# A change to a kernel

A Trainium2 kernel in raw Bass. Each change is traced through the code before it is run; then its result is given, and at the end why.

## The inputs

From the reference program:

~~~python
D_MODEL = 1024
BATCH = 1
SEQ = 256
DEPTH = 2
GRID_W = 64
CTX_LEN = 256
WIN_H = 8
WIN_W = 16
HD_A = 64
H_A = D_MODEL // 2 // HD_A
H_B = 4
DV_B = D_MODEL // 2 // H_B
DK_B = DV_B // 2
MLSTM_CHUNK = 64
HD_C = 128
H_C = D_MODEL // HD_C
KV_C = max(H_C // 4, 1)
Q_BLOCK = 128
ROPE_THETA = 10000.0
N_EXPERTS = 16
N_GROUPS = 4
EXP_PER_GROUP = N_EXPERTS // N_GROUPS
TOP_K = 2
D_FF_EXPERT = D_MODEL // 2
N_EVEN = (DEPTH + 1) // 2
N_ODD = DEPTH // 2
D_MIX = H_A * HD_A + H_B * DV_B
SIZES_EVEN = (H_A * HD_A, H_A * HD_A, H_A * HD_A,
              H_B * DK_B, H_B * DK_B, H_B * DV_B, H_B * DV_B, 4 * H_B)
D_IN_EVEN = sum(SIZES_EVEN)
SIZES_ODD = (H_C * HD_C, KV_C * HD_C, KV_C * HD_C)
D_IN_ODD = sum(SIZES_ODD)
EPS = 1e-6
NEG_BIG = -1e30
N_HEADS = 8
HEAD_DIM = 128
N_KV_HEADS = 2
ROPE_FRACTION_DIV = 4
ROPE_THETA_2 = 500000.0
IDX_HEADS = 8
IDX_DIM = 64
TOPK_MAX = 256
CONF_WIDTH = D_MODEL
CONF_KERNEL = 31
SC_WIDTH = D_MODEL
SC_KERNEL = 3
FFN_DIM = 2816
def setup_inputs(seed=0):
    out = dict(first_inputs(seed))
    for name, value in second_inputs(seed + 1).items():
        if name != "x":
            out[name + "_2"] = value
    return out
def setup_inputs(seed=0):
    import zlib
    import numpy as np
    out = dict(_drawn_inputs(seed))
    spreads = {}
    factors = {'na_q_norm_g': 8.0,
     'na_k_norm_g': 7.615,
     'na_rpb': 8.0,
     'gqa_q_norm_g': 5.25,
     'gqa_k_norm_g': 5.199,
     'q_norm_g_2': 5.98,
     'k_norm_g_2': 5.862,
     'conf_conv_b_2': 4.98,
     'conf_ln_b_2': 8.0,
     'ffn_conv_b_2': 4.958}
    for name, (base, spread) in spreads.items():
        noise = np.random.default_rng([zlib.crc32(name.encode()), seed]).standard_normal(out[name].shape)
        drawn = base * np.exp(spread * noise) if base else spread * noise
        out[name] = __import__('jax').numpy.asarray(drawn.astype(out[name].dtype))
    for name, factor in factors.items():
        out[name] = (out[name] * factor).astype(out[name].dtype)
    return out
~~~

## The kernel

This version passes the check below. Parts that the changes do not touch are left out, as marked.

~~~python
from contextlib import ExitStack
import numpy as np
import concourse.bass as bass
from concourse import mybir
F32 = mybir.dt.float32
BF16 = mybir.dt.bfloat16
ALU = mybir.AluOpType
ACT = mybir.ActivationFunctionType
AX = mybir.AxisListType.X
P = 128
D = 1024
KT = D // P
RING = 3
COLS = 512
# ... lines 15 to 28 left out
H_C, KV_C, HD_C = 8, 2, 128
# ... lines 30 to 44 left out
def build(nc, A, out):
    ctx = ExitStack()
    serial = [0]
    def sb(stack, name, shape, dt=F32):
        serial[0] += 1
        return stack.enter_context(nc.sbuf_tensor(name, shape, dt))
    def signal(name):
        return Signal(ctx.enter_context(nc.semaphore(name)))
    bank = [ctx.enter_context(nc.psum_tensor(f"bank{i}", [P, COLS], F32)) for i in range(8)]
    ring = [sb(ctx, f"ring{i}", [P, KT * COLS]) for i in range(RING)]
# ... lines 55 to 85 left out
            def _(eng):
                if before:
                    eng.wait_ge(stage_done.sem, before)
                fn(eng)
                eng.drain()
                eng.sem_inc(stage_done.sem, 1)
# ... lines 92 to 103 left out
    def stream(parts):
        n0 = chunks[0]
        @block.sync
        def _(sp):
            for j, pieces in enumerate(parts):
                n = n0 + j
                if n >= RING:
                    used, value = used_at[n - RING]
                    sp.wait_ge(used.sem, value)
                for off, src in pieces:
                    k, w = src.shape[1], src.shape[2]
                    if len(pieces) == 1:
                        dst = chunk(n)[:, 0:k * w].rearrange("p (k n) -> p k n", k=k)
                    else:
                        dst = chunk(n)[:, :].rearrange("p (k n) -> p k n", k=KT)[:, 0:k, off:off + w]
                    sp.dma_start(dst, src).then_inc(chunk_landed[n % RING].sem, 16)
                    chunk_landed[n % RING].n += 16
                landed_at[n] = chunk_landed[n % RING].n
        chunks[0] += len(parts)
        return n0
# ... lines 124 to 140 left out
    g_gain = sb(ctx, "g_gain", [P, 2, HD_C])
    g_rope = sb(ctx, "g_rope", [P, LT, 2, HD_C // 2])
# ... lines 143 to 148 left out
    st = Stage()
    @st.scalar
    def _(act):
        load(act, cond_landed, [(cond[:, :, :], A["cond"]), (cond_of[:, :], A["cond_of"])])
        load(act, x_landed, [(x[:, CT:CT + LT, :], A["x"][0].rearrange("(m p) d -> p m d", p=P)),
                             (x[:, 0:CT, :], A["ctx"][0].rearrange("(m p) d -> p m d", p=P))])
        load(act, params_landed,
             [(gcols[:, :, 0, :], A["norm_mix_cols"].rearrange("l p k -> p l k")),
              (gcols[:, :, 1, :], A["norm_ffn_cols"].rearrange("l p k -> p l k")),
              (bcols[:, :, :], A["ada_b_cols"].rearrange("l p k -> p l k")),
              (router_w[:, :, :], rows(A["router_w"])),
              (router_b[:, :], A["router_b"].unsqueeze(0).to_broadcast([P, N_EXP])),
              (na_gain[:, 0:1], A["na_q_gain"]), (na_gain[:, 1:2], A["na_k_gain"]), (na_window[:, :], A["window"]),
              (ml_gb[:, :], A["mlstm_gate_b"].to_broadcast([P, 16])),
              (g_gain[:, 0, :], A["gqa_q_norm_g"].to_broadcast([P, HD_C])),
              (g_gain[:, 1, :], A["gqa_k_norm_g"].to_broadcast([P, HD_C])),
              (g_rope[:, :, :, :], A["rope_grid"])])
    @st.gpsimd
    def _(pool):
        pool.memset(silu_c[:, :, :], 0.0)
        pool.memset(ident[:, :], 0.0)
        pool.memset(ones[:, :], 1.0)
        pool.memset(eps_col[:, :], EPS)
        pool.drain()
        pool.affine_select(out=ident[:, :], in_=ident[:, :], compare_op=ALU.not_equal, fill=1.0,
                           base=0, pattern=[[-1, P]], channel_multiplier=1)
    st.end()
    def normalise(tiles, xn):
        on_scalar, on_vector = normalise_programs(tiles, xn)
        st = Stage()
        st.scalar(on_scalar)
        st.vector(on_vector)
        st.end()
    def normalise_programs(tiles, xn):
        a0 = act_out.n
        def on_scalar(act):
            for i, m in enumerate(tiles):
                act.activation(xn[:, i, :], x[:, m, :], ACT.Square, accum_out=stats[:, 0, i:i + 1])
            act.drain()
            act.activation(stats[:, 1, 0:len(tiles)], stats[:, 0, 0:len(tiles)], ACT.Sqrt,
                           scale=1.0 / D, bias=eps_col[:, :]).then_inc(act_out.sem, 1)
        def on_vector(dve):
            dve.wait_ge(act_out.sem, a0 + 1)
            dve.reciprocal(stats[:, 2, 0:len(tiles)], stats[:, 1, 0:len(tiles)])
            dve.drain()
            for i, m in enumerate(tiles):
                dve.tensor_scalar(xn[:, i, :], x[:, m, :], stats[:, 2, i:i + 1], None, ALU.mult)
        act_out.n = a0 + 1
        return on_scalar, on_vector
    def turn(src, dst, n_tok, n_feat, mods=None):
        st = Stage()
        f0, a0 = bank_full.n, bank_free_act.n
        @st.tensor
        def _(pe):
            for k in range(n_feat):
                if k >= 8:
                    pe.wait_ge(bank_free_act.sem, a0 + k - 7)
                for i in range(n_tok):
                    mm = pe.transpose(bank[k % 8][:, i * P:(i + 1) * P], src(i, k), ident[:, :])
                mm.then_inc(bank_full.sem, 1)
        @st.scalar
        def _(act):
            for k in range(n_feat):
                act.wait_ge(bank_full.sem, f0 + k + 1)
                if mods is None:
                    a = act.activation(dst(k), bank[k % 8][:, 0:n_tok * P], ACT.Copy)
                else:
                    for lo, hi, scale, shift in mods(k):
                        a = act.activation(dst(k)[:, lo:hi], bank[k % 8][:, lo:hi], ACT.Identity,
                                           scale=scale, bias=shift)
                a.then_inc(bank_free_act.sem, 1)
# ... lines 220 to 222 left out
    def linear(lhs, tiles, parts, evac, on="vector", side=None, accumulate=None, lead=None):
# ... lines 224 to 232 left out
        stream([pieces for _, _, pieces in parts])
        st = Stage()
# ... lines 235 to 237 left out
        def _(pe):
            for c, (k_tiles, w, _) in enumerate(parts):
                arrived(pe, n0 + c)
                wt = chunk(n0 + c)[:, 0:k_tiles * w].rearrange("p (k n) -> p k n", k=k_tiles)
                for i, m in enumerate(tiles):
# ... lines 243 to 254 left out
        def reader(eng):
            if lead:
                lead(eng)
            for c in range(len(parts) // g):
                for i, m in enumerate(tiles):
# ... lines 260 to 273 left out
    def head_norm(views, d, tmp):
        on_vector, on_scalar = head_norm_programs(views, d, tmp)
        st = Stage()
        st.vector(on_vector)
        st.scalar(on_scalar)
        st.end()
    def head_norm_programs(views, d, tmp):
        n = [v.shape[1] for v in views]
        at = [sum(n[:j]) for j in range(len(n))]
        total = sum(n)
        a0, d0 = act_out.n, dve_out.n
        def on_vector(dve):
            for j, v in enumerate(views):
                sq = tmp[:, j % 2, 0:n[j] * d].rearrange("p (n d) -> p n d", d=d)
                dve.tensor_tensor(sq, v, v, ALU.mult)
                dve.drain()
                red = dve.tensor_reduce(stats[:, 0, at[j]:at[j] + n[j]], sq, AX, ALU.add)
            red.then_inc(dve_out.sem, 1)
            dve.wait_ge(act_out.sem, a0 + 1)
            dve.reciprocal(stats[:, 2, 0:total], stats[:, 1, 0:total])
            dve.drain()
            for j, v in enumerate(views):
                r = stats[:, 2, at[j]:at[j] + n[j]].unsqueeze(2).to_broadcast([P, n[j], d])
                dve.tensor_tensor(v, v, r, ALU.mult)
        def on_scalar(act):
            act.wait_ge(dve_out.sem, d0 + 1)
            act.activation(stats[:, 1, 0:total], stats[:, 0, 0:total], ACT.Sqrt,
                           scale=1.0 / d, bias=eps_col[:, :]).then_inc(act_out.sem, 1)
        act_out.n += 1
        dve_out.n += 1
        return on_vector, on_scalar
    def attend(units, probs, probsT, col):
        st = Stage()
# ... lines 307 to 311 left out
        def _(pe):
            for s in range(n + 2):
# ... lines 314 to 329 left out
                if s >= 2:
# ... lines 331 to 335 left out
                    for j, v in enumerate(vs):
# ... lines 337 to 340 left out
        def _(dve):
            for s in range(n + 2):
                if s < n:
                    dve.wait_ge(scores_ready.sem, s0 + s + 1)
                    dve.tensor_reduce(col[:, 1, s % 4:s % 4 + 1], S[s % 2][:, 0:units[s][1]], AX, ALU.max)
                    dve.drain()
                    dve.tensor_scalar(col[:, 0, s % 4:s % 4 + 1], col[:, 1, s % 4:s % 4 + 1], -1.0, None,
                                      ALU.mult).then_inc(max_ready.sem, 1)
                if 1 <= s <= n:
                    u = s - 1
                    dve.wait_ge(turned_ready.sem, t0 + u + 1)
                    dve.reciprocal(col[:, 3, u % 4:u % 4 + 1], col[:, 2, u % 4:u % 4 + 1])
                    if u >= 2:
                        dve.wait_ge(pv_ready.sem, v0 + u - 1)
                    dve.tensor_copy(probsT[:, u % 2, 0:units[u][1]],
                                    T[u % 2][:, 0:units[u][1]]).then_inc(probsT_ready.sem, 1)
        @st.scalar
        def _(act):
            for s in range(n + 2):
                if s < n:
                    act.wait_ge(max_ready.sem, m0 + s + 1)
                    if s >= 2:
                        act.wait_ge(turned_ready.sem, t0 + s - 1)
                    act.activation(probs[:, s % 2, 0:units[s][1]], S[s % 2][:, 0:units[s][1]], ACT.Exp,
                                   bias=col[:, 0, s % 4:s % 4 + 1],
                                   accum_out=col[:, 2, s % 4:s % 4 + 1]).then_inc(probs_ready.sem, 1)
                if s >= 2:
                    u = s - 2
                    act.wait_ge(probsT_ready.sem, pt0 + u + 1)
                    act.wait_ge(pv_ready.sem, v0 + u + 1)
                    dst = units[u][3]
                    act.activation(dst, O[u % 2][:, 0:dst.shape[1]], ACT.Copy,
                                   scale=col[:, 3, u % 4:u % 4 + 1]).then_inc(head_stored.sem, 1)
# ... lines 374 to 380 left out
    class Modulation:
        def __init__(self, todo, part, gates, rows_banks, sums_banks):
            self.todo, self.part, self.gates = todo, part, gates
# ... lines 384 to 393 left out
        def stream(self, f0, f1):
            for f in range(f0, f1):
                l, c = self.todo[f]
                self.number.append(chunks[0])
                used_at[chunks[0]] = (Signal(ada_rows.sem), self.r0 + f + 1)
                stream([[(0, rows(A["ada_w"][l])[:, :, c * COLS:(c + 1) * COLS])]])
        def product(self, pe, f):
            n = len(self.rows_banks)
            if f >= n:
                pe.wait_ge(ada_copied.sem, self.r0 + f - n + 1)
            if f and self.rows_banks == self.sums_banks:
                pe.wait_ge(ada_kept.sem, self.s0 + self.first[f])
            arrived(pe, self.number[f])
            wt = chunk(self.number[f])[:, :].rearrange("p (k n) -> p k n", k=KT)
            for k in range(KT):
                g = 32 * (k % 4)
                mm = pe.matmul(bank[self.rows_banks[f % n]][g:g + 32, :], silu_c[:, k, :], wt[:, k, :], start=(k < 4),
                               stop=(k >= 4))
            mm.then_inc(ada_rows.sem, 1)
        def sums(self, f):
            return range(self.first[f + 1] - self.first[f])
        def add_up(self, pe, f, conds):
            l, c = self.todo[f]
            pe.wait_ge(ada_copied.sem, self.r0 + f + 1)
            rows_of = self.part[f % len(self.part)]
# ... lines 419 to 430 left out
        def copy(self, act, f):
            act.wait_ge(ada_rows.sem, self.r0 + f + 1)
            if f >= len(self.part):
                act.wait_ge(ada_summed.sem, self.s0 + self.first[f - len(self.part) + 1])
            act.activation(self.part[f % len(self.part)], bank[self.rows_banks[f % len(self.rows_banks)]][:, :], ACT.Copy)\
                .then_inc(ada_copied.sem, 1)
        def keep(self, dve, f, conds):
            l, c = self.todo[f]
            v, gate = mod_kind[c // 2]
            for cond in conds:
# ... lines 441 to 443 left out
                if gate:
                    g = self.gates[l][:, v, cond, c % 2 * COLS:(c % 2 + 1) * COLS]
# ... lines 446 to 456 left out
    def begin():
        with ExitStack() as mem:
            xn = sb(mem, "xn_first", [P, 4, D])
            part = sb(mem, "ada_part_first", [P, 2, COLS])
            on_scalar, on_vector = normalise_programs(list(range(4)), xn)
            first = Modulation([(0, c) for c in range(4)], [part[:, b, :] for b in range(2)], None, [6], [7])
            first.stream(0, 4)
            st = Stage()
            @st.scalar
            def _(act):
                act.wait_ge(cond_landed.sem, cond_landed.n)
                act.activation(silu_c[:, :, 0:2], cond[:, :, :], ACT.Silu).then_inc(silu_ready.sem, 1)
                act.wait_ge(x_landed.sem, x_landed.n)
                on_scalar(act)
                for f in range(4):
                    first.copy(act, f)
            @st.vector
            def _(dve):
                on_vector(dve)
                dve.wait_ge(params_landed.sem, params_landed.n)
                for f in range(4):
                    first.keep(dve, f, [0])
            @st.tensor
            def _(pe):
                pe.wait_ge(silu_ready.sem, 1)
                for f in range(5):
                    if f < 4:
                        first.product(pe, f)
                    if f:
                        first.add_up(pe, f - 1, [0])
# ... lines 487 to 504 left out
    def project_out(o, w, tiles, gateb, g):
        turn(lambda i, k: o[:, i, k * P:(k + 1) * P], lambda k: hT[:, k, 0:len(tiles) * P], len(tiles), KT)
        with ExitStack() as mem:
            tmp = sb(mem, f"po{serial[0]}", [P, 2, COLS])
            def evac(eng, c, i, b):
                m, cols = tiles[i], slice(c * COLS, (c + 1) * COLS)
                t = tmp[:, i % 2, :]
# ... lines 512 to 517 left out
            linear(lambda c, m, k: hT[:, k, tiles.index(m) * P:(tiles.index(m) + 1) * P], tiles,
                   [(KT, COLS, [(0, rows(w)[:, :, c * COLS:(c + 1) * COLS])]) for c in range(D // COLS)], evac)
    def moe(l, tiles, gateb):
# ... lines 521 to 525 left out
        def sem(name):
            return ctx.enter_context(nc.semaphore(f"{name}{l}"))
        with ExitStack() as mem:
# ... lines 529 to 539 left out
            turn(lambda i, k: hT[:, (k % 2) * 4 + i, (k // 2) * P:(k // 2 + 1) * P],
                 lambda k: h_tok[:, k // 2, (k % 2) * COLS:(k % 2 + 1) * COLS], 4, 2 * nt)
# ... lines 542 to 576 left out
            place = {what: j for j, what in enumerate(order)}
# ... lines 578 to 585 left out
            def _(sp):
# ... lines 587 to 594 left out
                with sp.Fori(0, n_passes(sp)) as p:
                    for j, (which, e) in enumerate(order):
# ... lines 597 to 609 left out
            def _(pe):
# ... lines 611 to 644 left out
                def down(p, e):
# ... lines 646 to 648 left out
                    for half in range(2):
                        pe.wait_ge(ye_ready, p * 32 + (2 * e + half + 1))
                        for k in range(4):
                            mm = pe.matmul(bank[5 + half][0:SLOTS, :], hidT[:, k, :],
                                           w[:, k, half * COLS:(half + 1) * COLS], start=(k == 0), stop=(k == 3))
# ... lines 654 to 697 left out
            def _(act):
                def finish(p, e):
                    act.wait_ge(y_stored[e % 2], p * 128 + (16 * (e // 2) + ahead_of_stores))
                    for half in range(2):
                        act.wait_ge(down_done, p * 32 + (2 * e + half + 5))
                        act.activation(ye[:, e % 2, half * COLS:(half + 1) * COLS], bank[5 + half][0:SLOTS, :],
# ... lines 704 to 723 left out
            def _(dve):
# ... lines 725 to 730 left out
                with dve.Fori(0, n_passes(dve)) as p:
# ... lines 732 to 756 left out
                    for i, m in enumerate(tiles):
# ... lines 758 to 770 left out
    def route(l, mem, rank, wgt, first, mine, iota, passes, nt, keep_rows):
# ... lines 772 to 780 left out
        before = sb(mem, f"r_before{l}", [P, P])
# ... lines 782 to 785 left out
        st = Stage()
        @st.gpsimd
        def _(pool):
            pool.iota(prio[:, :], pattern=[[-1, N_EXP]], base=N_EXP, channel_multiplier=0,
                      allow_small_or_imprecise_dtypes=True)
            pool.iota(iota[:, :], pattern=[[1, P]], base=0, channel_multiplier=0,
                      allow_small_or_imprecise_dtypes=True)
            pool.iota(base[:, :], pattern=[[SLOTS, N_EXP]], base=0, channel_multiplier=0,
                      allow_small_or_imprecise_dtypes=True)
            pool.iota(token[:, :], pattern=[[P, nt]], base=0, channel_multiplier=1,
                      allow_small_or_imprecise_dtypes=True)
            pool.affine_select(out=before[:, :], in_=ones[:, :], compare_op=ALU.is_gt, fill=0.0,
                               base=0, pattern=[[1, P]], channel_multiplier=-1)
        @st.tensor
        def _(pe):
            for m in range(nt):
                for k in range(KT):
                    mm = pe.matmul(bank[m][:, 0:N_EXP], hT[:, k, m * P:(m + 1) * P], router_w[:, k, :],
                                   start=(k == 0), stop=(k == KT - 1))
            mm.then_inc(bank_full.sem, 1)
        @st.scalar
        def _(act):
            keep_rows(act)
            act.wait_ge(bank_full.sem, f0 + 1)
            for m in range(nt):
                act.activation(sc[:, m, :], bank[m][:, 0:N_EXP], ACT.Sigmoid)
        bank_full.n += 1
        st.end()
        st = Stage()
        @st.vector
        def _(dve):
# ... lines 817 to 831 left out
            for j, (a, b) in enumerate([(0, 1), (0, 2), (0, 3), (1, 2), (1, 3), (2, 3)]):
# ... lines 833 to 856 left out
            for c, h in enumerate((hot, hot2)):
# ... lines 858 to 869 left out
        st = Stage()
        f0 = bank_full.n
        @st.tensor
        def _(pe):
            for m in range(nt):
                for b in range(m + 1):
                    mm = pe.matmul(bank[0][:, m * N_EXP:(m + 1) * N_EXP], before[:, :] if b == m else ones[:, :],
                                   sel[:, b, :], start=(b == 0), stop=(b == m))
            for m in range(nt):
                mm = pe.matmul(bank[1][:, 0:N_EXP], ones[:, :], sel[:, m, :], start=(m == 0), stop=(m == nt - 1))
            mm.then_inc(bank_full.sem, 1)
        @st.vector
        def _(dve):
            dve.wait_ge(bank_full.sem, f0 + 1)
            pos = bank[0][:, 0:nt * N_EXP].rearrange("p (m e) -> p m e", m=nt)
            for c, h in enumerate((hot, hot2)):
# ... lines 886 to 891 left out
            for c, h in enumerate((hot, hot2)):
# ... lines 893 to 907 left out
    def even_mixer(gates):
        with ExitStack() as outer:
            early = sb(outer, "e_early", [P, 4 * H_B * (DV_B + 1) + 4 * H_B * DV_B])
            wo_landed = signal("wo_landed")
            heads_and_attention(gates, early, wo_landed)
            project_even(gates, early, wo_landed)
    def heads_and_attention(gates, early, wo_landed):
        with ExitStack() as mem:
# ... lines 916 to 940 left out
            part = e_t
# ... lines 942 to 946 left out
            def sig(name):
                return ctx.enter_context(nc.semaphore(f"e_{name}"))
# ... lines 949 to 971 left out
            pieces = {"g": (16, [(0, w[:, :, MG:MG + 16])]), "qk": (COLS, [(0, w[:, :, MQ:MQ + COLS])]),
                      "v": (COLS, [(0, w[:, :, MV:MV + COLS])]), "o": (COLS, [(0, w[:, :, MO:MO + COLS])])}
            for p in range(4):
                pieces[f"p{p}"] = (384, [(P * j, w[:, :, a + P * p:a + P * (p + 1)]) for j, a in enumerate((AQ, AK, AV))])
# ... lines 976 to 978 left out
            for qr in range(ROWS):
                b = qr % 2
                for h in range(H_A):
                    at = h * n_r * n_c + (7 - qr) * n_c + 15 - 63
                    src = bass.AP(tensor=rpb.tensor, offset=at, ap=[[1, GRID_W], [n_c, ROWS], [1, GRID_W]])
                    dst = bias[64 * b:64 * b + 64, qr // 2, h, :].rearrange("p (r c) -> p r c", c=GRID_W)
                    loads.append((dst, src))
            loads += [(gates[0][:, g, s, :], A["ada_b"][0:1, p * D:(p + 1) * D].to_broadcast([P, D]))
                      for g, p in enumerate((2, 5)) for s in range(2)]
            loads += [(gates[1][:, g, 0, :], A["ada_b"][1:2, p * D:(p + 1) * D].to_broadcast([P, D]))
                      for g, p in enumerate((2, 5))]
            allocated = stage_done.n
            number = {}
            def take(name):
                number[name] = chunks[0]
                used_at[chunks[0]] = (Signal(dense_full), 4 * names.index(name) + 4)
                stream([pieces[name][1]])
# ... lines 996 to 998 left out
            def _(sp):
                sp.wait_ge(stage_done.sem, allocated)
                load(sp, bias_landed, loads)
            for name in names[3:6]:
                take(name)
            rest = Modulation([(0, c) for c in range(4, 12)], [part[:, b, :] for b in range(2)], gates, [7], [7])
            rest.stream(0, 1)
            take("p2")
            rest.stream(1, 2)
            take("p3")
            @block.sync
            def _(sp):
                sp.wait_ge(val_full, 8)
                sp.wait_ge(hm_ready, 1)
                load(sp, wo_landed, [(early[:, 0:KT * COLS].rearrange("p (k n) -> p k n", k=KT),
                                      rows(A["even_w_out"][0])[:, :, 0:COLS])])
            rest.stream(2, 8)
# ... lines 1016 to 1020 left out
            def cap_of(r, j):
                lo = span(r, j).start // P
                first = -lo + j
                at = 0 if r == 0 else 5 - first
                return cap[:, at:at + (span(r, j).stop - span(r, j).start) // P, :]
# ... lines 1026 to 1029 left out
            def _(pe):
# ... lines 1031 to 1039 left out
                def slots_of_rows():
                    pe.wait_ge(prep_dve, ROWS_READY)
                    for t in range(4):
                        for q, r in enumerate((rowI, rowM, rowF)):
# ... lines 1044 to 1163 left out
                for g in range(N_SLOTS):
                    for f, at in enumerate(products):
                        if g - at - 1 in rest.sums(f):
                            rest.add_up(pe, f, [g - at - 1])
                    for f, at in enumerate(products):
                        if g == at:
                            if f == 0:
                                pe.wait_ge(val_kept, N_RUNS)
                            rest.product(pe, f)
# ... lines 1173 to 1225 left out
            def _(act):
                def keep(g):
# ... lines 1228 to 1254 left out
                def turned_pair(p):
                    for a, dst in enumerate((nqT, nkT)):
# ... lines 1257 to 1283 left out
                for g in range(N_SLOTS):
                    if 1 <= g <= N_DENSE:
                        keep(g - 1)
                    for f, at in enumerate(products):
                        if g == at:
                            rest.copy(act, f)
# ... lines 1290 to 1322 left out
            def _(dve):
# ... lines 1324 to 1465 left out
                        ins.then_inc(biased, 1)
                for g in range(N_SLOTS):
                    if g == 4:
                        split_gates()
                    if g == 6:
                        scan_rows()
                    if g == 8:
                        take_slots()
                    if g == 9:
                        take_columns()
                    if g in (10, 11):
                        add_window(g - 10)
                    n = g - RUN0
                    if 1 <= n <= N_RUNS:
                        finish(n - 1)
                    if 0 <= n < N_RUNS:
                        dve.wait_ge(max_full, n + 1)
                        if n == 0:
                            dve.wait_ge(masks_made, 1)
                        weigh(n, 0)
                        for j in range(4):
                            if j < 3:
                                weigh(n, j + 1)
                            apply(n, j)
                    if g >= PAIR0 and (g - PAIR0) % 4 == 0 and (g - PAIR0) // 4 < 4:
                        norm_pair((g - PAIR0) // 4)
                        dve.drain()
                    s = g - S0
                    if 0 <= s < N_STEPS:
                        row_max(s)
                    for f, at in enumerate(products):
                        if g - at - 1 in rest.sums(f):
                            rest.keep(dve, f, [g - at - 1])
                    if 1 <= s <= N_STEPS:
                        take_probs(s - 1)
                    if g == PAIR0:
                        norm_mlstm()
                    if g == PAIR0 + 1:
                        scale_mlstm()
            @st.gpsimd
            def _(pool):
                pool.memset(flip[:, :], 0.0)
                pool.memset(rev[:, :], 0.0)
                pool.memset(cap[:, :, :], 0.0)
                pool.memset(vaug[:, :, :, DV_B:DV_B + 1], 1.0)
                pool.drain()
                for b in range(2):
                    pool.affine_select(out=flip[:, 64 * b:64 * b + 64], in_=flip[:, 64 * b:64 * b + 64],
                                       compare_op=ALU.not_equal, fill=1.0, base=-(64 * b + 63),
                                       pattern=[[1, 64]], channel_multiplier=1)
                pool.affine_select(out=rev[:, :], in_=rev[:, :], compare_op=ALU.not_equal, fill=1.0,
                                   base=-(P - 1), pattern=[[1, P]], channel_multiplier=1)
                pool.affine_select(out=cap[:, 0, :], in_=cap[:, 0, :], compare_op=ALU.is_ge, fill=BIG, base=0,
                                   pattern=[[1, P]], channel_multiplier=-1)
                pool.affine_select(out=cap[:, 5, :], in_=cap[:, 5, :], compare_op=ALU.is_ge, fill=BIG, base=0,
                                   pattern=[[-1, P]], channel_multiplier=1)
                pool.drain()
                pool.sem_inc(masks_made, 1)
            st.end()
            for sig_of, per_step in zip(steps_of, (2, 1, 2, 2, 1, 1, 1)):
                sig_of.n += N_STEPS * per_step
    def project_even(gates, early, wo_landed):
        with ExitStack() as mem:
            tmp = sb(mem, "po_even", [P, 2, COLS])
            part = sb(mem, "po_part", [P, 4, COLS])
            late = sb(mem, "po_w", [P, KT * COLS])
# ... lines 1532 to 1547 stand in the diff
                for half in range(2 * N_T):
                    t, lo = half // 2, 4 * (half % 2)
                    c, m = t // 4, t % 4
                    for f, a in enumerate(at):
                        if half == a + 2:
                            second.add_up(pe, f, [0])
                    for f, a in enumerate(at):
                        if half == a:
                            second.product(pe, f)
                    if half % 8 == 0:
                        pe.wait_ge(wo_landed.sem, 16 * (c + 1))
                    if lo == 0 and t >= 4:
                        pe.wait_ge(po_kept, t - 3)
                    for j in range(4):
                        k = (lo + j + 4) % KT
                        mm = pe.matmul(bank[t % 4][:, :], hT[:, k, m * P:(m + 1) * P], wt[c][:, k, :],
                                       start=(lo + j == 0), stop=(lo + j == KT - 1))
                    if lo:
                        mm.then_inc(po_full, 1)
            @st.scalar
            def _(act):
                for f in range(len(at)):
                    second.copy(act, f)
            @st.vector
            def _(dve):
                for half in range(2 * N_T):
                    t = half // 2
                    c, m = t // 4, t % 4
                    for f, a in enumerate(at):
                        if half == a + 2:
                            second.keep(dve, f, [0])
                    if half % 2:
                        cols = slice(c * COLS, (c + 1) * COLS)
                        dve.wait_ge(po_full, t + 1)
                        dve.drain()
                        dve.tensor_tensor(tmp[:, t % 2, :], bank[t % 4][:, :], gates[0][:, 0, int(m < CT), cols], ALU.mult)
                        dve.drain()
                        dve.tensor_tensor(x[:, m, cols], tmp[:, t % 2, :], x[:, m, cols], ALU.add).then_inc(po_kept, 1)
            st.end()
    def odd_mixer(gates):
        gateb = gates[1]
        with ExitStack() as mem:
            nq = H_C * HD_C
            q = sb(mem, "gq", [P, LT, nq])
            kv = sb(mem, "gkv", [P, 4, 512])
            o = sb(mem, "go", [P, LT, D])
            w = rows(A["odd_w_in"][0])
            linear(lambda c, m, k: hT[:, k, m * P:(m + 1) * P], [2, 3],
                   [(KT, COLS, [(0, w[:, :, c * COLS:(c + 1) * COLS])]) for c in range(2)],
                   lambda eng, c, i, b: eng.activation(q[:, i, c * COLS:(c + 1) * COLS], b[:, :], ACT.Copy),
                   on="scalar")
            linear(lambda c, m, k: hT[:, k, m * P:(m + 1) * P], range(4), [(KT, COLS, [(0, w[:, :, nq:nq + COLS])])],
                   lambda eng, c, i, b: eng.activation(kv[:, i, :], b[:, :], ACT.Copy), on="scalar")
            gain, rope = g_gain, g_rope
            tmp = sb(mem, "g_tmp", [P, 2, 1024])
            qT = sb(mem, "g_qT", [P, H_C, 256])
            kT = sb(mem, "g_kT", [P, KV_C, 512])
            probs = sb(mem, "g_probs", [P, 2, 512])
# ... lines 1606 to 1622 stand in the diff
                    c = rope[:, i, 0, :].unsqueeze(1).to_broadcast([P, n, HD_C // 2])
                    s = rope[:, i, 1, :].unsqueeze(1).to_broadcast([P, n, HD_C // 2])
                    half = n * HD_C // 2
                    a, b = [tmp[:, 0, j * half:(j + 1) * half].rearrange("p (n f) -> p n f", n=n) for j in range(2)] \
                        if half <= 512 else [None, None]
                    e, f = [tmp[:, 1, j * half:(j + 1) * half].rearrange("p (n f) -> p n f", n=n) for j in range(2)]
                    dve.tensor_tensor(a, x0, c, ALU.mult)
                    dve.tensor_tensor(b, x1, s, ALU.mult)
                    dve.tensor_tensor(e, x0, s, ALU.mult)
                    dve.tensor_tensor(f, x1, c, ALU.mult)
                    dve.drain()
# ... lines 1634 to 1639 stand in the diff
            units = []
            for h in range(H_C):
                g = h // (H_C // KV_C)
                for i in range(LT):
                    units.append(([(qT[:, h, i * P:(i + 1) * P], kT[:, g, :], 0, True, True)], 512,
                                  [kv[:, j, 256 + g * HD_C:256 + (g + 1) * HD_C] for j in range(4)],
                                  o[:, i, h * HD_C:(h + 1) * HD_C]))
            attend(units, probs, probsT, col)
            project_out(o, A["odd_w_out"][0], [2, 3], gateb, 0)
    tiles2 = [2, 3]
    small = {}
    def load_second_block(mem):
        small["rope"] = sb(mem, "s_rope", [P, LT, 2, 16])
        small["ropei"] = sb(mem, "s_ropei", [P, LT, 2, 8])
        small["causal"] = sb(mem, "s_causal", [P, LT, S_LAT])
        loads = [(small["rope"][:, :, :, :], A["rope_seq"]), (small["ropei"][:, :, :, :], A["rope_idx"]),
                 (small["causal"][:, :, :], A["causal"])]
        for l in range(2):
            t = small[l] = {name: sb(mem, f"s_{name}{l}", shape) for name, shape in (
                ("gcols", [P, 2, KT]), ("cw", [P, KT, CONF_K]), ("sw", [P, KT, SC_K]), ("vec", [P, 3, KT]),
                ("gain", [P, 2, HD_C]), ("fw", [P, 2 * FT, 3]), ("fb", [P, 2 * FT]))}
            loads += [(t["gcols"][:, 0, :], A["norm1_cols"][l]), (t["gcols"][:, 1, :], A["norm2_cols"][l]),
                      (t["cw"][:, :, :], A["conf_w"][l]), (t["sw"][:, :, :], A["sc_w"][l]),
                      (t["gain"][:, 0, :], A["q_norm_g_2"][l:l + 1, :].to_broadcast([P, HD_C])),
                      (t["gain"][:, 1, :], A["k_norm_g_2"][l:l + 1, :].to_broadcast([P, HD_C])),
                      (t["fw"][:, :, :], A["ffn_w"][l]), (t["fb"][:, :], A["ffn_b"][l])]
            loads += [(t["vec"][:, j, :], A[n][l]) for j, n in enumerate(("conf_b", "ln_g", "ln_b"))]
        before = stage_done.n
        def issue():
            @block.sync
            def _(sp):
                sp.wait_ge(stage_done.sem, before)
                load(sp, second_landed, loads)
        small["issue"] = issue
    def hybrid_layers(spare):
        PAD = 32
        xT = x[:, 0:2, :].rearrange("p m (k t) -> p (m k) t", t=S_LAT)
        h = hT[:, :, 0:S_LAT]
        aside = hT[:, :, S_LAT:2 * S_LAT]
        rel, probs, probsT = aside[:, 0:4, :], aside[:, 4:6, :], aside[:, 6:8, :]
        qkv = sb(ctx, "y_qkv", [P, LT, QKV2])
        glu = sb(ctx, "y_glu", [P, KT, PAD + S_LAT])
        cx = sb(ctx, "y_cx", [P, KT, 2 + S_LAT])
        conf = sb(ctx, "y_conf", [P, KT, S_LAT])
        sc = sb(ctx, "y_sc", [P, KT, S_LAT])
        gT = sb(ctx, "y_gates", [P, 3 * KT, S_LAT])
        qT = sb(ctx, "y_qT", [P, 8, S_LAT])
        kT = sb(ctx, "y_kT", [P, 2, S_LAT])
        iqT = sb(ctx, "y_iqT", [P, 4, S_LAT])
        ikT = sb(ctx, "y_ikT", [P, S_LAT])
        ik2 = sb(ctx, "y_ik", [P, LT, P])
        score = sb(ctx, "y_score", [P, LT, S_LAT])
        mask = sb(ctx, "y_mask", [P, LT, S_LAT])
        top = sb(ctx, "y_top", [P, LT, 8])
        col = sb(ctx, "y_col", [P, 4, 4])
        gate = spare[:, 0, 0, :].rearrange("p (b n) -> p b n", b=2)
        weighed = spare[:, 1, 0, :].rearrange("p (b n) -> p b n", b=2)
        sacc = sb(ctx, "y_sacc", [P, 2, 2, S_LAT])
        mean = sb(ctx, "y_mean", [P, S_LAT])
        root = sb(ctx, "y_root", [P, S_LAT])
        hid = gT[:, 0:FT, :]
        tmp = gT[:, 14:24, :].rearrange("p (j f) t -> p j (f t)", j=2)
        acc = conf[:, :, :].rearrange("p (b j) t -> p b j t", b=2)
        merged = cx[:, :, 2:2 + S_LAT]
        conf_sq = glu[:, :, PAD:PAD + S_LAT]
        def oT(head):
            return qkv[:, head // 4, (head % 4) * S_LAT:(head % 4 + 1) * S_LAT]
        kinds = [("qkv", 5), ("a", 4), ("c", 4), ("cb", 2), ("g", 6), ("sc", 2), ("at", 2), ("cf", 2), ("o", 2),
# ... lines 1708 to 1710 left out
        qkv_w = [COLS] * 4 + [QKV2 - 4 * COLS]
        k_of_split = [(0, 8), (8, 8), (16, 6)]
        FULL, TILES = len(paired), 16
        def order(kind):
            of = {"qkv": 0, "cb": 5, "g": 7, "a": 0, "c": 4, "sc": 8, "at": 10, "cf": 12}
            return of[kind]
        ACT_KINDS, ACT_N, DVE_KINDS, DVE_N = ("qkv", "cb", "g"), 13, ("a", "c", "sc", "at", "cf"), 14
        def sig(name):
            return ctx.enter_context(nc.semaphore(f"y_{name}"))
# ... lines 1720 to 1738 left out
        number = {(l, s): n0 + l * len(slots) + j for l in range(2) for j, s in enumerate(slots)}
# ... lines 1740 to 1753 left out
        for l in range(2):
# ... lines 1755 to 1757 left out
            def cols(w, c, lo=0, width=COLS):
                return [(0, w[:, :, lo + c * COLS:lo + c * COLS + width])]
            for s in slots:
# ... lines 1761 to 1774 left out
                elif kind == "dn":
                    k0, kn = k_of_split[c % 3]
                    parts.append([(0, w_down[:, k0:k0 + kn, c // 3 * COLS:(c // 3 + 1) * COLS])])
                else:
                    name = {"sc": "w_sc_out_2", "at": "w_attn_out_2", "cf": "w_conf_out_2", "o": "w_o_2"}[kind]
# ... lines 1780 to 1790 left out
        stream(parts)
# ... lines 1792 to 1815 left out
        st = Stage()
        @st.tensor
        def _(pe):
            def slab(l, s, k):
                n = number[l, s]
                arrived(pe, n)
                return chunk(n)[:, 0:k * COLS].rearrange("p (k n) -> p k n", k=k)
# ... lines 1823 to 1873 left out
            def turn_heads(l, t):
# ... lines 1875 to 1881 left out
                for a, rows_of in enumerate(sources):
# ... lines 1883 to 1885 left out
            def index_scores(l, m):
                if m == 0:
                    pe.wait_ge(turned_kept, 8 * l + 3)
                for b, (head, i) in enumerate(jobs[4 * m:4 * m + 4]):
# ... lines 1890 to 1894 left out
            def attention_step(l, s):
# ... lines 1896 to 1914 left out
                if s >= 2:
# ... lines 1916 to 1920 left out
                    v = V2 + head // 4 * HD_C
                    for j in range(i + 1):
                        mm = pe.matmul(O[:, 0:P], qkv[:, j, v:v + HD_C], probsT[:, u % 2, j * P:(j + 1) * P], start=(j == 0),
# ... lines 1924 to 2009 left out
            for l in range(2):
# ... lines 2011 to 2030 left out
                for c in range(2):
                    products(l, ("at", c), oT)
# ... lines 2033 to 2042 left out
        def _(act):
# ... lines 2044 to 2051 left out
            def keep(l, s):
# ... lines 2053 to 2055 left out
                if kind in ("sc", "at", "cf"):
                    return
                act.wait_ge(full, full_at(l, s))
                if kind == "qkv":
                    for i in range(LT):
                        ins = act.activation(qkv[:, i, c * COLS:c * COLS + qkv_w[c]], b[i][:, 0:qkv_w[c]], ACT.Copy)
# ... lines 2062 to 2128 left out
            for l in range(2):
                for c in range(5):
                    keep(l, ("qkv", c))
                act.wait_ge(qk_squared, l + 1)
                act.activation(stats[:, 1, 0:20], stats[:, 0, 0:20], ACT.Sqrt, scale=1.0 / HD_C, bias=eps_col[:, :])\
                    .then_inc(qk_root, 1)
                before = None
                for kind in ("a", "c", "cb", "g"):
                    for c in range(dict(kinds)[kind]):
                        s = (kind, c)
                        if before:
                            keep(l, before)
# ... lines 2141 to 2151 left out
                keep(l, before)
# ... lines 2153 to 2155 left out
                for c in range(11):
                    up(l, c)
                    if l == 1 and c == 2:
                        for q in range(4):
                            act.wait_ge(back_full, q + 1)
                            act.activation(x[:, CT + q // 2, (q % 2) * COLS:(q % 2 + 1) * COLS], bank[4 + q][:, :],
# ... lines 2162 to 2166 left out
        def _(dve):
# ... lines 2168 to 2180 left out
            def rotate(v, table, i, n, half):
# ... lines 2182 to 2184 left out
                a, b, e, f = [tmp[:, i, j * 160:j * 160 + n * half].rearrange("p (n f) -> p n f", n=n) for j in range(4)]
# ... lines 2186 to 2205 left out
            def prepare_heads(l):
                gain = small[l]["gain"]
                qk = [qkv[:, i, 0:1280].rearrange("p (n d) -> p n d", d=HD_C) for i in range(LT)]
                for i in range(LT):
                    sq = tmp[:, i, 0:1280].rearrange("p (n d) -> p n d", d=HD_C)
# ... lines 2211 to 2217 left out
                for i in range(LT):
                    r = stats[:, 2, 10 * i:10 * i + 10].unsqueeze(2).to_broadcast([P, 10, HD_C])
                    dve.tensor_tensor(qk[i], qk[i], r, ALU.mult)
                dve.drain()
                for i in range(LT):
                    for lo, hi, g, f in ((0, 8, 0, HD_C ** -0.5), (8, 10, 1, 1.0)):
                        v = qk[i][:, lo:hi, :]
                        dve.scalar_tensor_tensor(v, v, f, gain[:, g, :].unsqueeze(1).to_broadcast([P, hi - lo, HD_C]),
# ... lines 2226 to 2231 left out
            def keep(l, s):
                kind, c = s
                p = 2 * (paired.index(s) % 2)
                if kind not in ("a", "c"):
                    return
                n = 8 * l + c + (4 if kind == "c" else 0)
                dve.wait_ge(gate_ready, n + 1)
                dst, pad = (glu, PAD) if kind == "a" else (cx, 2)
                dve.tensor_tensor(dst[:, 2 * c:2 * c + 2, pad:pad + S_LAT], bank[p][:, :].rearrange("p (f t) -> p f t", f=2),
                                  gate[:, n % 2, :].rearrange("p (f t) -> p f t", f=2), ALU.mult).then_inc(freed_dve, 1)
            def index(l, m):
                for b, (head, i) in enumerate(jobs[4 * m:4 * m + 4]):
# ... lines 2244 to 2326 left out
            def merge(l, s):
                kind, c = s
                g = {"cf": 0, "at": 1, "sc": 2}[kind]
# ... lines 2330 to 2370 left out
            for l in range(2):
# ... lines 2372 to 2374 left out
                for kind in ("a", "c", "cb", "g"):
                    for c in range(dict(kinds)[kind]):
                        s = (kind, c)
                        if before:
                            keep(l, before)
# ... lines 2380 to 2397 left out
                for kind in ("sc", "at", "cf"):
# ... lines 2399 to 2408 left out
            for c in range(2):
                for i in range(LT):
                    dve.wait_ge(tile_full, tile_at(1, "dn", 2 * c + i))
                    xc = x[:, CT + i, c * COLS:(c + 1) * COLS]
# ... lines 2413 to 2438 left out
        def _(sp):
            for c in range(2):
                for i in range(LT):
                    sp.wait_ge(out_ready, 2 * c + i + 1)
                    sp.dma_start(out[0, i * P:(i + 1) * P, c * COLS:(c + 1) * COLS],
                                 x[:, CT + i, c * COLS:(c + 1) * COLS]).then_inc(out_landed, 16)
            sp.wait_ge(out_landed, 64)
    def first_layer(l, gates):
        if l:
            modulated(modc[l], 0, list(range(4)))
        (even_mixer, odd_mixer)[l](gates)
        tiles = list(range(4)) if l == 0 else [2, 3]
        modulated(modc[l], 1, tiles)
        moe(l, tiles, gates[l])
    def program():
        begin()
        gates = [None, sb(ctx, "gateb1", [P, 2, 1, D])]
        with ExitStack() as mem:
            gates[0] = sb(mem, "gateb0", [P, 2, 2, D])
            first_layer(0, gates)
        load_second_block(ctx)
        first_layer(1, gates)
        hybrid_layers(gates[1])
# ... lines 2462 to 2516 left out
~~~

## The check

Each version is built for the chip and then run in the instruction-level simulator with its race detector on. The run must end, and the outputs must be finite and agree with the reference within bounds. A version can fail by a data race, a semaphore race, a deadlock, NaN or inf, wrong values, a read of memory that it has not written, or a refusal by the build. The simulator fills memory that was never written with NaN and refuses most reads of bytes that still belong to an earlier tile.

## Change 1, to the kernel above

~~~diff
--- before.py
+++ after.py
@@ -1532,16 +1532,16 @@
             N_T = 8
             po_full, po_kept = [ctx.enter_context(nc.semaphore(n)) for n in ("po_full", "po_kept")]
             wt = [b[:, 0:KT * COLS].rearrange("p (k n) -> p k n", k=KT) for b in (early, late)]
-            at = [1, 2, 3, 4, 5, 6, 7, 9, 10, 11, 12, 13]
-            second = Modulation([(1, c) for c in (0, 1, 2, 3, 6, 7, 8, 9, 4, 5, 10, 11)],
+            at = [1, 3, 9, 11]
+            second = Modulation([(1, c) for c in range(4)],
                                 [part[:, b, :] for b in range(4)], gates, [4, 5], [6, 7])
             allocated = stage_done.n
-            second.stream(0, 3)
+            second.stream(0, 2)
             @block.sync
             def _(sp):
                 sp.wait_ge(stage_done.sem, allocated)
                 load(sp, wo_landed, [(wt[1], rows(A["even_w_out"][0])[:, :, COLS:2 * COLS])])
-            second.stream(3, 12)
+            second.stream(2, 4)
             st = Stage()
             @st.tensor
             def _(pe):
@@ -1606,17 +1606,37 @@
             probsT = sb(mem, "g_probsT", [P, 2, 512])
             col = sb(mem, "g_col", [P, 4, 4])
             qv = [q[:, i, :].rearrange("p (n d) -> p n d", d=HD_C) for i in range(LT)]
+            part = sb(mem, "g_part", [P, 4, COLS])
+            late = Modulation([(1, c) for c in (6, 7, 8, 9, 4, 5, 10, 11)], [part[:, b, :] for b in range(4)], gates,
+                              [0, 1], [2, 3])
+            late.stream(0, 8)
             small["issue"]()
             kvv = [kv[:, i, 0:256].rearrange("p (n d) -> p n d", d=HD_C) for i in range(4)]
-            head_norm(qv + kvv, HD_C, tmp)
+            on_vector, on_scalar = head_norm_programs(qv + kvv, HD_C, tmp)
             st = Stage()
+            @st.tensor
+            def _(pe):
+                for f in range(10):
+                    if f < 8:
+                        late.product(pe, f)
+                    if f >= 2:
+                        late.add_up(pe, f - 2, [0])
+            @st.scalar
+            def _(act):
+                for f in range(8):
+                    late.copy(act, f)
+                    if f == 1:
+                        on_scalar(act)
             @st.vector
             def _(dve):
+                on_vector(dve)
                 for j, v in enumerate(qv + kvv):
                     gv = gain[:, int(j >= LT), :].unsqueeze(1).to_broadcast([P, v.shape[1], HD_C])
                     dve.scalar_tensor_tensor(v, v, HD_C ** -0.5 if j < LT else 1.0, gv, ALU.mult, ALU.mult)
                 dve.drain()
-                for v, i in [(qv[0], 0), (qv[1], 1), (kvv[2], 0), (kvv[3], 1)]:
+                for f in range(2):
+                    late.keep(dve, f, [0])
+                for turn_of, (v, i) in enumerate([(qv[0], 0), (qv[1], 1), (kvv[2], 0), (kvv[3], 1)]):
                     n = v.shape[1]
                     pairs = v.rearrange("p n (f t) -> p n f t", t=2)
                     x0, x1 = pairs[:, :, :, 0], pairs[:, :, :, 1]
@@ -1634,6 +1654,9 @@
                     dve.tensor_tensor(x0, a, b, ALU.subtract)
                     dve.tensor_tensor(x1, e, f, ALU.add)
                     dve.drain()
+                    if turn_of < 3:
+                        for late_f in range(2 + 2 * turn_of, 4 + 2 * turn_of):
+                            late.keep(dve, late_f, [0])
             st.end()
             turn(lambda i, k: q[:, i, k * P:(k + 1) * P], lambda k: qT[:, k, :], LT, H_C)
             turn(lambda i, k: kv[:, i, k * P:(k + 1) * P], lambda k: kT[:, k, :], 4, KV_C)
~~~

### Trace

**Step 1, the hunks.**
- Hunk 1, `project_even`: `at` shrinks from 12 entries to `[1, 3, 9, 11]`. `second` covers c = 0..3 of layer 1 on rows banks 4, 5 and sums banks 6, 7. The streams split 2 + 2 around the `wo_landed` load.
- Hunk 2, `odd_mixer`: adds `g_part` [P, 4, 512] and `late` (8 products, rows banks 0, 1, sums banks 2, 3), plus eight ring chunks before `small["issue"]()`. The separate `head_norm` stage disappears. Its two programs now run inside the gain/rotation stage, and new tensor and scalar programs join them.
- Hunk 3: `late.keep` of 2..7 runs between the rotations.

**Step 2, schedule of `second`.** There are 16 halves.
- PE: half 1 runs product 0, half 3 runs add_up 0 then product 1, and half 5 runs add_up 1. Half 8 waits for `wo_landed` at 32, half 9 runs product 2, half 11 runs add_up 2 then product 3, and half 13 runs add_up 3.
- DVE keeps at halves 3, 5, 11 and 13, and all are below 16.
- At half 10, t = 5, and PE waits for `po_kept` >= 2. DVE reaches that after `po_full` 2, which PE has already passed.
- Scalar loops over `range(len(at))`, which is 4.
- On sync, the fourth chunk waits for the first chunk's `ada_rows`, raised at half 1. The `wo_landed` load precedes it and waits only for `allocated`. No cycle arises.

**Step 3, are all twelve modulation pieces still made, and in time?** `second` makes 0, 1, 2, 3 and `late` makes 6, 7, 8, 9, 4, 5, 10, 11. `modulated(modc[1], 0, ...)` runs before `odd_mixer`. `modulated(modc[1], 1, ...)` and the gates in `project_out` and `moe` run after its stage. Layer 0 uses `gates[0]`. Which slots of `modc` each call reads is left out. In `odd_mixer`, `gates` is the list, so `self.gates[l]` with l = 1 resolves to `gateb1`, allocated in `program` before layer 0 and filled with biases by the even mixer's loads. Coverage holds.

**Step 4, could the new stage deadlock?**
- Scalar: copy 0, copy 1, then `act.wait_ge(dve_out.sem, d0 + 1)`.
- DVE: the squares and reductions need nothing from `late`. `red` raises `dve_out`, and DVE then waits for `act_out` a0 + 1.
- PE: products 0 and 1 have free banks. At f = 2, product 2 waits for `ada_copied` r0 + 1, then add_up 0 runs. At f = 3, product 3 waits for r0 + 2, then add_up 1 runs. At f = 4, product 4 waits for r0 + 3, and add_up 2 reuses a sums bank after keep 0 (that wait is in left-out lines).
- Copies 0 and 1 never depend on a keep, so scalar reaches the square root, DVE is released and keep 0 follows.
- Copy 4 waits for the first sum, issued at PE f = 2. Copy 7 waits for sum 3, issued at f = 5. PE's last trips, f = 8 and 9, only add up 6 and 7.
- Keeps: 0, 1, then 2, 3 / 4, 5 / 6, 7 at `turn_of` 0, 1, 2, making eight. No cycle is found.

**Step 5, ring and sync queue.** Late chunk j waits for its predecessor three back: linear's chunks for the first three, then `ada_rows` r0 + 1 and onward. PE raises those in the stage, which depends only on earlier stages. `small["issue"]` follows on sync and waits for an old `stage_done`. The ring total before `moe(1)` is unchanged (12 against 4 + 8). Before `moe(0)` it is 8 fewer. The left-out lines decide how `moe` picks slots, so nothing is claimed there.

**Step 6, PSUM.** The linear evacuations ended with a stage drain. In the new stage PE writes banks 0, 1 and scalar reads them under `ada_rows` and `ada_copied`. PE writes banks 2, 3 and DVE reads them. The head-norm instructions touch only SBUF. The next `turn` starts a new stage. No new bank conflict appears in the printed lines.

**Step 7, names and `g_part`.** The rotation rebinds `f` as an access pattern, but the inner loop uses `late_f`, and the earlier `for f in range(2)` finishes first. `g_part` adds 8 KiB per partition. Scalar writes it through `copy` before `add_up` reads it, under `ada_copied`. The full space total has left-out members and cannot be formed.

**Step 8, neighbours on DVE where the stage boundary was removed.** The old order was `on_vector`, then the stage's `eng.drain()` and `stage_done`, then the gain multiply. The new text is
`on_vector(dve)`
`for j, v in enumerate(qv + kvv): ... dve.scalar_tensor_tensor(v, v, ...)`.
The tail of `on_vector` is `for j, v in enumerate(views): ... dve.tensor_tensor(v, v, r, ALU.mult)` with no drain after it. Six views give six writes: q0, q1, kv0, kv1, kv2, kv3. Then six in-place updates read the same ranges in the same order. Is any drain or wait between the write of q0 and its read? The last drain precedes the six multiplies, after `dve.reciprocal`. The next one follows all six gain multiplies. `prepare_heads` places `dve.drain()` between exactly this pair of operations.

**Step 9, does the distance rescue it?** Between the write and read of q0 stand five other DVE instructions, and the same holds for each view. The Trainium skill's VectorE page says that the pipeline flush after each operation does not make a same-engine read-after-write safe, and that a semaphore or one intervening DVE operation removed the measured staleness. On silicon the values would therefore probably be right. The intervening operation is an observation rather than an ordering edge, and the same page reports that the vendor's compiler requires a semaphore for such a pair. A detector that asks for a drain or semaphore sees an unordered write and read of `gq`, and likewise of `gkv`. The simulated values themselves would stay correct.

**Step 10, the remaining DVE neighbours.** A drain follows the gain multiplies before keeps 0 and 1 and the first rotation. Each rotation ends in a drain before the next keeps. The rotation scratch `tmp` was last read by reductions, with drains between. On scalar, `on_scalar` reads `stats` written by DVE under `dve_out`, and DVE reads the root under `act_out`.

**Step 11, weighing.** Scheduling, banks, ring and coverage hold in the printed lines. The one fault is the drain lost with the `head_norm` stage, leaving in-place read-after-write on `gq` and `gkv` with nothing to order it. The forecast is a reported data race on the normalised heads. The main doubt is whether five intervening instructions satisfy the detector.

Verdict before the run: it fails with a data race (chance of passing: 30 in 100).

### Result

The version failed with a data race.

~~~text
RaceCondition: Single-core race (core 0)
READ(gq) without proper synchronization with prior op WRITE(gq) which is DVE instruction #509, but this READ is only synchronized with DVE instructions through #508.
Prior Instruction I-5583 : DVE TensorTensor out=[dt.float32@gq_set:[[2048, 128], [1, 1024]]] in=[dt.float32@gq_set:[[2048, 128], [1, 1024]], dt.float32@stats_set+128:[[192, 128], [1, 8], [0, 128]]] op=AluOpType.mult 
Current Instruction I-5589 : DVE TensorScalarPtr out=[dt.float32@gq_set:[[2048, 128], [1, 1024]]] in=[dt.float32@gq_set:[[2048, 128], [1, 1024]], 0.08838834764831845, dt.float32@g_gain_set:[[256, 128], [0, 8], [1, 128]]] op0=AluOpType.mult reverse0=False op1=AluOpType.mult reverse1=False apply_transpose=False is_tensor_scalar_addr=False is_scalar_tensor_tensor=True is_tensor_tensor_scan=False negate_second_output=False 
~~~

## Trying a fix

Step 8 found it. I-5583 is the `on_vector` multiply writing q0, DVE #509; I-5589, six instructions later, is q0's gain multiply with 0.0883 = `HD_C ** -0.5`. Synchronisation reaches only #508. Replacing `head_norm` removed the boundary drain; one drain between the loops covers all six views.

~~~diff
--- before.py
+++ after.py
@@ -1631,4 +1631,5 @@
             def _(dve):
                 on_vector(dve)
+                dve.drain()
                 for j, v in enumerate(qv + kvv):
                     gv = gain[:, int(j >= LT), :].unsqueeze(1).to_broadcast([P, v.shape[1], HD_C])
~~~

The drain follows all six normalising multiplies and precedes all six gain multiplies, so every view of `gq` and `gkv` is ordered. It changes no semaphore count and adds no memory, and no other engine's wait depends on its position. The remaining rotations already have drains. The risk is a later fault, hidden by this early stop, in left-out lines of `keep` and `add_up` or in the shifted ring chunks; the printed schedule makes passing likely. Chance of passing: 88 in 100.

The patched version passed the check.

The pass confirms that one drain orders the reads of `gq` and `gkv` for the check; the patched version was not run on a chip. The drain is a real ordering: it puts back on DVE what the closing drain of the `head_norm` stage gave. "no other engine's wait depends on its position" is too strong: the keeps come behind the drain, and their results may be awaited.

## Why change 1 failed

The message asks for synchronisation between a DVE write of `gq` and the DVE read that follows it, and the passing patch shows that a drain gives it. Before the change, the closing `eng.drain()` of the `head_norm` stage and the next stage's wait on `stage_done` supplied it. On a chip, the VectorE page's measurements found one intervening operation enough to remove staleness; five stand here.

On a chip. Only the checker objects to this; by the code and the pages no harm to the result on a chip follows (not run).

The trace in hindsight. The forecast of the trace was right. Step 8 decided it by asking what stood between the write and the read of q0, and step 9 counted five intervening instructions, which the message bears out. Recounted: six views; three linear chunks ahead of the eight late ones; 12 pieces against 4 + 8; `g_part` at 8 KiB; copy 7 waiting on the sum issued at f = 5.

The result settles the doubt of step 11: five intervening instructions do not satisfy the detector. The pass of the patched version, which differs from the failing one only by the drain, also settles the schedule, ring, bank and space questions of steps 2 to 7 for the simulator. Steps 3, 4, 5 and 7 leaned in part on left-out lines and said so. No second fault showed.

To carry over. When two stages are merged into one, list what the removed stage end ordered on each single engine as well as across engines. For the check, a VectorE read of what an earlier VectorE instruction wrote needs a drain between the two, or a wait on a semaphore that follows the write's completion; the five instructions between them here did not replace it.
